# SBUF layout reordered: the per-phase overlay area moves ahead of the long-lived buffers and gets a fixed size, `STAGE`; the raw weight ring moves to the end; some buffers inside the phases change places

A Trainium2 kernel in raw Bass, reviewed for correctness before it was run.

## The reference

~~~python
import math
import jax, jax.numpy as jnp
from jax import lax
import numpy as np
D_MODEL = 1024
BATCH = 1
SEQ = 256
DEPTH = 1
HEAD_DIM = 64
FOX_HEADS = 8
DIFF_HEADS = 4
FOX_WIDTH = FOX_HEADS * HEAD_DIM
DIFF_WIDTH = DIFF_HEADS * 2 * HEAD_DIM
MIX_WIDTH = FOX_WIDTH + DIFF_WIDTH
IN_WIDTH = 3 * FOX_WIDTH + FOX_HEADS + 3 * DIFF_WIDTH
D_FF = ((8 * D_MODEL // 3 + 255) // 256) * 256
BLOCK_Q = 128
EPS = 1e-6
def _rms(x, g):
    xf = x.astype(jnp.float32)
    y = xf * lax.rsqrt(jnp.mean(xf * xf, axis=-1, keepdims=True) + EPS)
    return (y * g.astype(jnp.float32)).astype(x.dtype)
def _to_blocks(t):
    b, h, s = t.shape[:3]
    nb = s // BLOCK_Q
    t = t.reshape((b, h, nb, BLOCK_Q) + t.shape[3:])
    return jnp.moveaxis(t, 2, 0)
def _from_blocks(t):
    nb, b, h, bq, d = t.shape
    return jnp.moveaxis(t, 0, 2).reshape(b, h, nb * bq, d)
def _fox_attention(q, k, v, log_f):
    s_len = q.shape[2]
    scale = 1.0 / math.sqrt(q.shape[-1])
    cum = jnp.cumsum(log_f, axis=-1)
    key_pos = jnp.arange(s_len)
    starts = jnp.arange(s_len // BLOCK_Q) * BLOCK_Q
    def one_block(args):
        qi, ci, st = args
        s = jnp.einsum('bhqd,bhkd->bhqk', qi, k, preferred_element_type=jnp.float32) * scale
        s = s + ci[..., :, None] - cum[..., None, :]
        qpos = st + jnp.arange(BLOCK_Q)
        mask = key_pos[None, :] <= qpos[:, None]
        p = jax.nn.softmax(jnp.where(mask, s, -jnp.inf), axis=-1)
        return jnp.einsum('bhqk,bhkd->bhqd', p.astype(v.dtype), v)
    out = lax.map(one_block, (_to_blocks(q), _to_blocks(cum), starts))
    return _from_blocks(out)
def _diff_attention(q1, q2, k1, k2, v, lam, slopes):
    s_len = q1.shape[2]
    scale = 1.0 / math.sqrt(q1.shape[-1])
    key_pos = jnp.arange(s_len)
    starts = jnp.arange(s_len // BLOCK_Q) * BLOCK_Q
    def one_block(args):
        q1i, q2i, st = args
        qpos = st + jnp.arange(BLOCK_Q)
        dist = (qpos[:, None] - key_pos[None, :]).astype(jnp.float32)
        alibi = -slopes[:, None, None] * dist
        mask = dist >= 0
        s1 = jnp.einsum('bhqd,bhkd->bhqk', q1i, k1, preferred_element_type=jnp.float32) * scale + alibi
        s2 = jnp.einsum('bhqd,bhkd->bhqk', q2i, k2, preferred_element_type=jnp.float32) * scale + alibi
        p = (jax.nn.softmax(jnp.where(mask, s1, -jnp.inf), axis=-1)
             - lam * jax.nn.softmax(jnp.where(mask, s2, -jnp.inf), axis=-1))
        return jnp.einsum('bhqk,bhkd->bhqd', p.astype(v.dtype), v)
    out = lax.map(one_block, (_to_blocks(q1), _to_blocks(q2), starts))
    return _from_blocks(out)
def _modulate(x, g, shift, scale):
    return _rms(x, g) * (1.0 + scale[:, None, :]) + shift[:, None, :]
def first_inputs(seed: int = 0) -> dict:
    key = jax.random.key(seed)
    ks = jax.random.split(key, 20)
    f32 = jnp.float32
    nrm = lambda k, shape, s: jax.random.normal(k, shape, f32) * s
    d = D_MODEL
    return {
        "x": nrm(ks[0], (BATCH, SEQ, d), 1.0),
        "c": nrm(ks[1], (BATCH, d), 1.0),
        "ln1_g": 1.0 + nrm(ks[2], (DEPTH, d), 0.02),
        "ln2_g": 1.0 + nrm(ks[3], (DEPTH, d), 0.02),
        "w_ada": nrm(ks[4], (DEPTH, d, 6 * d), 0.5 * d ** -0.5),
        "b_ada": nrm(ks[5], (DEPTH, 6 * d), 0.02),
        "w_in": nrm(ks[6], (DEPTH, d, IN_WIDTH), d ** -0.5),
        "b_f": 1.5 + nrm(ks[7], (DEPTH, FOX_HEADS), 0.1),
        "fox_qk_g": 1.0 + nrm(ks[8], (DEPTH, 2, HEAD_DIM), 0.02),
        "diff_qk_g": 1.0 + nrm(ks[9], (DEPTH, 2, HEAD_DIM), 0.02),
        "diff_lam": nrm(ks[10], (DEPTH, 4, HEAD_DIM), 0.1),
        "diff_norm_g": 1.0 + nrm(ks[11], (DEPTH, 2 * HEAD_DIM), 0.02),
        "w_out": nrm(ks[12], (DEPTH, MIX_WIDTH, d), MIX_WIDTH ** -0.5),
        "w_gate": nrm(ks[13], (DEPTH, d, D_FF), d ** -0.5),
        "w_up": nrm(ks[14], (DEPTH, d, D_FF), d ** -0.5),
        "w_down": nrm(ks[15], (DEPTH, D_FF, d), D_FF ** -0.5),
    }
def first_block(x, c, ln1_g, ln2_g, w_ada, b_ada, w_in, b_f, fox_qk_g, diff_qk_g,
              diff_lam, diff_norm_g, w_out, w_gate, w_up, w_down):
    b, s, d = x.shape
    cond = jax.nn.silu(c)
    slopes = 2.0 ** (-8.0 * jnp.arange(1, DIFF_HEADS + 1, dtype=jnp.float32) / DIFF_HEADS)
    splits = np.cumsum([FOX_WIDTH, FOX_WIDTH, FOX_WIDTH, FOX_HEADS,
                        DIFF_WIDTH, DIFF_WIDTH]).tolist()
    for l in range(DEPTH):
        mod = cond @ w_ada[l] + b_ada[l]
        sh1, sc1, g1, sh2, sc2, g2 = jnp.split(mod, 6, axis=-1)
        h = _modulate(x, ln1_g[l], sh1, sc1)
        u = h @ w_in[l]
        fq, fk, fv, fg, dq, dk, dv = jnp.split(u, splits, axis=-1)
        heads = lambda t, n, hd: t.reshape(b, s, n, hd).transpose(0, 2, 1, 3)
        fq = _rms(heads(fq, FOX_HEADS, HEAD_DIM), fox_qk_g[l, 0])
        fk = _rms(heads(fk, FOX_HEADS, HEAD_DIM), fox_qk_g[l, 1])
        fv = heads(fv, FOX_HEADS, HEAD_DIM)
        log_f = jax.nn.log_sigmoid(fg.astype(jnp.float32) + b_f[l].astype(jnp.float32))
        log_f = log_f.transpose(0, 2, 1)
        fox_out = _fox_attention(fq, fk, fv, log_f)
        dq = dq.reshape(b, s, DIFF_HEADS, 2, HEAD_DIM).transpose(0, 2, 3, 1, 4)
        dk = dk.reshape(b, s, DIFF_HEADS, 2, HEAD_DIM).transpose(0, 2, 3, 1, 4)
        dq = _rms(dq, diff_qk_g[l, 0])
        dk = _rms(dk, diff_qk_g[l, 1])
        dv = heads(dv, DIFF_HEADS, 2 * HEAD_DIM)
        lam_init = 0.8 - 0.6 * math.exp(-0.3 * l)
        lv = diff_lam[l].astype(jnp.float32)
        lam = jnp.exp(jnp.sum(lv[0] * lv[1])) - jnp.exp(jnp.sum(lv[2] * lv[3])) + lam_init
        diff_out = _diff_attention(dq[:, :, 0], dq[:, :, 1], dk[:, :, 0], dk[:, :, 1], dv, lam, slopes)
        diff_out = _rms(diff_out, diff_norm_g[l]) * (1.0 - lam_init)
        mixed = jnp.concatenate([
            fox_out.transpose(0, 2, 1, 3).reshape(b, s, FOX_WIDTH),
            diff_out.transpose(0, 2, 1, 3).reshape(b, s, DIFF_WIDTH)], axis=-1)
        x = x + g1[:, None, :] * (mixed @ w_out[l])
        h2 = _modulate(x, ln2_g[l], sh2, sc2)
        y = (jax.nn.silu(h2 @ w_gate[l]) * (h2 @ w_up[l])) @ w_down[l]
        x = x + g2[:, None, :] * y
    return x
PLE_DIM = 256
SGU_CHUNK = 128
SGU_GROUPS = 8
SGU_WIDTH = D_MODEL
SGU_GROUP_DIM = SGU_WIDTH // SGU_GROUPS
ATT_HEADS = 16
ATT_WIDTH = ATT_HEADS * HEAD_DIM
MOBA_BLOCK = 256
MOBA_TOPK = 3
Q_CHUNK = 64
REL_BUCKETS = 32
REL_MAX_DIST = 1024
D_FF_2 = 4 * D_MODEL
SPLITS = (SGU_WIDTH, SGU_WIDTH, ATT_WIDTH, ATT_WIDTH, ATT_WIDTH, D_MODEL, D_MODEL)
IN_COLS = sum(SPLITS)
def rms_norm(x, g):
    xf = x.astype(jnp.float32)
    y = xf * lax.rsqrt(jnp.mean(xf * xf, axis=-1, keepdims=True) + EPS)
    return (y * g.astype(jnp.float32)).astype(x.dtype)
def layer_norm(x, g, b):
    xf = x.astype(jnp.float32)
    mu = jnp.mean(xf, axis=-1, keepdims=True)
    xc = xf - mu
    y = xc * lax.rsqrt(jnp.mean(xc * xc, axis=-1, keepdims=True) + EPS)
    return (y * g.astype(jnp.float32) + b.astype(jnp.float32)).astype(x.dtype)
def rel_bucket(dist):
    n = jnp.maximum(dist, 0)
    max_exact = REL_BUCKETS // 2
    nf = jnp.maximum(n, max_exact).astype(jnp.float32)
    large = max_exact + (jnp.log(nf / max_exact) / math.log(REL_MAX_DIST / max_exact)
                         * (REL_BUCKETS - max_exact)).astype(jnp.int32)
    large = jnp.minimum(large, REL_BUCKETS - 1)
    return jnp.where(n < max_exact, n, large)
def sgu_mixer(u, v, w_s, b_s, ln_g, ln_b):
    B, S, _ = u.shape
    nc = S // SGU_CHUNK
    v = layer_norm(v, ln_g, ln_b)
    vg = v.reshape(B, nc, SGU_CHUNK, SGU_GROUPS, SGU_GROUP_DIM)
    causal = jnp.tril(jnp.ones((SGU_CHUNK, SGU_CHUNK), dtype=bool))
    w = jnp.where(causal, w_s, 0).astype(v.dtype)
    mixed = jnp.einsum('gts,bnsgc->bntgc', w, vg) + b_s.T[None, None, :, :, None].astype(v.dtype)
    return u * mixed.reshape(B, S, SGU_WIDTH)
_gather_blocks = jax.vmap(jax.vmap(lambda blocks, idx: blocks[idx]))
def moba_attention(q, k, v, rel_bias):
    B, H, S, dh = q.shape
    nb = S // MOBA_BLOCK
    topk = min(MOBA_TOPK, nb)
    kb = k.reshape(B, H, nb, MOBA_BLOCK, dh)
    vb = v.reshape(B, H, nb, MOBA_BLOCK, dh)
    k_mean = jnp.mean(kb.astype(jnp.float32), axis=3).astype(k.dtype)
    scale = dh ** -0.5
    table = rel_bias.T
    h_idx = jnp.arange(H)[None, :, None, None, None]
    pos_in_block = jnp.arange(MOBA_BLOCK)
    n_chunks = S // Q_CHUNK
    q_chunks = q.reshape(B, H, n_chunks, Q_CHUNK, dh).transpose(2, 0, 1, 3, 4)
    n_sel = topk * MOBA_BLOCK
    def one_chunk(args):
        c, q_c = args
        q_pos = c * Q_CHUNK + jnp.arange(Q_CHUNK)
        own = (c * Q_CHUNK) // MOBA_BLOCK
        gate = jnp.einsum('bhqd,bhnd->bhqn', q_c, k_mean).astype(jnp.float32)
        gate = jnp.where(jnp.arange(nb) < own, gate, -jnp.inf)
        _, sel = lax.top_k(gate, topk)
        sel_valid = sel < own
        k_sel = _gather_blocks(kb, sel)
        v_sel = _gather_blocks(vb, sel)
        s_sel = jnp.einsum('bhqd,bhqkmd->bhqkm', q_c, k_sel).astype(jnp.float32) * scale
        k_pos_sel = sel[..., None] * MOBA_BLOCK + pos_in_block
        dist_sel = q_pos[:, None, None] - k_pos_sel
        s_sel = s_sel + table[h_idx, rel_bucket(dist_sel)].astype(jnp.float32)
        s_sel = jnp.where(sel_valid[..., None], s_sel, -jnp.inf)
        k_own = lax.dynamic_index_in_dim(kb, own, axis=2, keepdims=False)
        v_own = lax.dynamic_index_in_dim(vb, own, axis=2, keepdims=False)
        s_own = jnp.einsum('bhqd,bhmd->bhqm', q_c, k_own).astype(jnp.float32) * scale
        dist_own = q_pos[:, None] - (own * MOBA_BLOCK + pos_in_block)[None, :]
        s_own = s_own + table[:, rel_bucket(dist_own)].astype(jnp.float32)
        s_own = jnp.where(dist_own >= 0, s_own, -jnp.inf)
        s_all = jnp.concatenate([s_sel.reshape(B, H, Q_CHUNK, n_sel), s_own], axis=-1)
        probs = jax.nn.softmax(s_all, axis=-1).astype(v.dtype)
        p_sel = probs[..., :n_sel].reshape(B, H, Q_CHUNK, topk, MOBA_BLOCK)
        p_own = probs[..., n_sel:]
        return (jnp.einsum('bhqkm,bhqkmd->bhqd', p_sel, v_sel)
                + jnp.einsum('bhqm,bhmd->bhqd', p_own, v_own))
    out = lax.map(one_chunk, (jnp.arange(n_chunks), q_chunks))
    return out.transpose(1, 2, 0, 3, 4).reshape(B, H, S, dh)
def second_inputs(seed: int = 0) -> dict:
    key = jax.random.key(seed)
    ks = jax.random.split(key, 20)
    f32 = jnp.float32
    nrm = lambda k, shape, s: jax.random.normal(k, shape, f32) * s
    L = DEPTH
    return {
        "x": nrm(ks[0], (BATCH, SEQ, D_MODEL), 1.0),
        "p": nrm(ks[1], (DEPTH, BATCH, SEQ, PLE_DIM), 1.0),
        "norm_mix_g": 1.0 + nrm(ks[2], (L, D_MODEL), 0.05),
        "w_in": nrm(ks[3], (L, D_MODEL, IN_COLS), D_MODEL ** -0.5),
        "w_sgu_spatial": nrm(ks[4], (L, SGU_GROUPS, SGU_CHUNK, SGU_CHUNK), SGU_CHUNK ** -0.5),
        "b_sgu_spatial": 1.0 + nrm(ks[5], (L, SGU_GROUPS, SGU_CHUNK), 0.1),
        "ln_v_g": 1.0 + nrm(ks[6], (L, SGU_WIDTH), 0.05),
        "ln_v_b": nrm(ks[7], (L, SGU_WIDTH), 0.02),
        "rel_bias": nrm(ks[8], (REL_BUCKETS, ATT_HEADS), 0.5),
        "w_out": nrm(ks[9], (L, D_MODEL, D_MODEL), D_MODEL ** -0.5),
        "norm_ffn_g": 1.0 + nrm(ks[10], (L, D_MODEL), 0.05),
        "w_ff1": nrm(ks[11], (L, D_MODEL, D_FF_2), D_MODEL ** -0.5),
        "w_ff2": nrm(ks[12], (L, D_FF_2, D_MODEL), D_FF_2 ** -0.5),
        "norm_ple_g": 1.0 + nrm(ks[13], (L, D_MODEL), 0.05),
        "w_ple_gate": nrm(ks[14], (L, D_MODEL, D_MODEL), D_MODEL ** -0.5),
        "w_ple_proj": nrm(ks[15], (L, PLE_DIM, D_MODEL), PLE_DIM ** -0.5),
        "norm_final_g": 1.0 + nrm(ks[16], (D_MODEL,), 0.05),
    }
def second_block(x, p, norm_mix_g, w_in, w_sgu_spatial, b_sgu_spatial, ln_v_g, ln_v_b, rel_bias,
              w_out, norm_ffn_g, w_ff1, w_ff2, norm_ple_g, w_ple_gate, w_ple_proj, norm_final_g):
    B, S, _ = x.shape
    offsets = np.cumsum(SPLITS)[:-1].tolist()
    for i in range(DEPTH):
        h = rms_norm(x, norm_mix_g[i])
        proj = h @ w_in[i]
        za_u, za_v, q, k, v_att, g_a, g_b = jnp.split(proj, offsets, axis=-1)
        y_a = sgu_mixer(jax.nn.gelu(za_u), jax.nn.gelu(za_v), w_sgu_spatial[i], b_sgu_spatial[i],
                        ln_v_g[i], ln_v_b[i])
        heads = lambda t: t.reshape(B, S, ATT_HEADS, HEAD_DIM).transpose(0, 2, 1, 3)
        y_b = moba_attention(heads(q), heads(k), heads(v_att), rel_bias)
        y_b = y_b.transpose(0, 2, 1, 3).reshape(B, S, ATT_WIDTH)
        merged = jax.nn.sigmoid(g_a) * y_a + jax.nn.sigmoid(g_b) * y_b
        x = x + merged @ w_out[i]
        h = rms_norm(x, norm_ffn_g[i])
        x = x + jnp.square(jax.nn.relu(h @ w_ff1[i])) @ w_ff2[i]
        gate = jax.nn.sigmoid(rms_norm(x, norm_ple_g[i]) @ w_ple_gate[i])
        x = x + gate * (p[i] @ w_ple_proj[i])
    return rms_norm(x, norm_final_g)
def setup_inputs(seed=0):
    out = dict(first_inputs(seed))
    for name, value in second_inputs(seed + 1).items():
        if name != "x":
            out[name + "_2"] = value
    return out
def reference(
    x, c, ln1_g, ln2_g, w_ada, b_ada, w_in, b_f, fox_qk_g, diff_qk_g, diff_lam, diff_norm_g,
    w_out, w_gate, w_up, w_down, p_2, norm_mix_g_2, w_in_2, w_sgu_spatial_2, b_sgu_spatial_2,
    ln_v_g_2, ln_v_b_2, rel_bias_2, w_out_2, norm_ffn_g_2, w_ff1_2, w_ff2_2, norm_ple_g_2,
    w_ple_gate_2, w_ple_proj_2, norm_final_g_2,
):
    x = first_block(
        x, c, ln1_g, ln2_g, w_ada, b_ada, w_in, b_f, fox_qk_g, diff_qk_g, diff_lam, diff_norm_g,
        w_out, w_gate, w_up, w_down,
    )
    return second_block(
        x, p_2, norm_mix_g_2, w_in_2, w_sgu_spatial_2, b_sgu_spatial_2, ln_v_g_2, ln_v_b_2,
        rel_bias_2, w_out_2, norm_ffn_g_2, w_ff1_2, w_ff2_2, norm_ple_g_2, w_ple_gate_2,
        w_ple_proj_2, norm_final_g_2,
    )
_drawn_inputs = setup_inputs
def setup_inputs(seed=0):
    import zlib
    import numpy as np
    out = dict(_drawn_inputs(seed))
    spreads = {}
    factors = {'ln1_g': 8.0,
     'ln2_g': 8.0,
     'b_f': 8.0,
     'fox_qk_g': 8.0,
     'diff_qk_g': 8.0,
     'diff_lam': 3.128,
     'diff_norm_g': 25.732,
     'ln_v_g_2': 41.912,
     'ln_v_b_2': 64.0,
     'norm_ple_g_2': 200.0,
     'norm_mix_g_2': 8.0,
     'b_sgu_spatial_2': 8.0,
     'rel_bias_2': 27.093,
     'norm_ffn_g_2': 8.0,
     'p_2': 8.0,
     'w_ple_gate_2': 8.0,
     'w_ple_proj_2': 8.0}
    for name, (base, spread) in spreads.items():
        noise = np.random.default_rng([zlib.crc32(name.encode()), seed]).standard_normal(out[name].shape)
        drawn = base * np.exp(spread * noise) if base else spread * noise
        out[name] = __import__('jax').numpy.asarray(drawn.astype(out[name].dtype))
    for name, factor in factors.items():
        out[name] = (out[name] * factor).astype(out[name].dtype)
    return out
~~~

## The kernel before

This version passed the check below.

Parts that the change does not touch are left out, as marked.

~~~python
from contextlib import ExitStack
from math import exp as _exp
import numpy as np
import concourse.bass as bass
from concourse import mybir
F32 = mybir.dt.float32
F32R = mybir.dt.float32r
ALU = mybir.AluOpType
ACT = mybir.ActivationFunctionType
AX = mybir.AxisListType.X
P = 128
D = 1024
S = 256
TB = S // P
KC = D // P
HD = 64
FOX, DIFF, MOBA = 8, 4, 16
GATE = HD + FOX
W = 512
DFF = 2816
DFF2 = 4096
EPS = 1e-6
MASKED = -1e30
BUCKETS = 32
LAM_INIT = 0.8 - 0.6 * _exp(0.0)
SKEW = 384
RAW, SPL = 5, 3
C_ID, C_MASK, C_ALIBI, C_HOT = 0, 128, 384, 1408
C_ALL = C_HOT + SKEW
V_LN1, V_B1, V_LN2, V_MIX, V_FFN, V_PLE, V_BS, V_QK, V_DN = 0, 8, 24, 32, 40, 48, 56, 64, 68
V_ALL = 69
V_EARLY = V_LN2
V_C = V_ALL + 3
PAIRS = FOX // 2 + DIFF + MOBA // 2
FOX_P, DIFF_P = FOX // 2, DIFF
BETWEEN = {"fox": (2, 1, 2, 1, 2), 1: (2, 1, 2, 1, 1), 2: (3, 1, 1, 0, 1), 3: (2, 0, 2, 0, 1),
           "diff": (2, 0, 1, 0, 1), 7: (1, 0, 1, 0, 2),
           "moba": (2, 0, 1, 0, 1), 8: (2, 0, 1, 0, 0), 15: (2, 1, 1, 1, 1)}
def kind_of(u):
    return "fox" if u < FOX_P else "diff" if u < FOX_P + DIFF_P else "moba"
def plan():
    tiles, slabs, order = [], [], []
    def tile(name, n, chunks, operand, width=W):
        tiles.append(dict(name=name, n=n, K=chunks, operand=operand, width=width))
        return len(tiles) - 1
    def slab(T, weight, col, k0, chunks=4, width=W):
        s = len(slabs)
        slabs.append(dict(weight=weight, row=k0 * P, chunks=chunks, col=col, cols=width))
        return [("piece", dict(T=T, k=k0 + j, slab=s, off=j * width, first=j == 0, last=j == chunks - 1))
                for j in range(chunks)]
    def whole(name, n, weight, col, operand, width=W):
        T = tile(name, n, KC, operand, width)
        return slab(T, weight, col, 0, 4, width) + slab(T, weight, col, 4, 4, width) + [("evac", T)]
    def long(name, n, weight, operand, chunks):
        T = tile(name, n, chunks, operand)
        out = []
        for k0 in range(0, chunks, 4):
            out += slab(T, weight, n * W, k0, min(4, chunks - k0))
        return out + [("evac", T)]
    def halves(name, weight, col, operand, ahead, between, after=()):
        Ts = [tile(name, n, KC, operand) for n in range(2)]
        out = slab(Ts[0], weight, col, 0) + ahead + slab(Ts[1], weight, col + W, 0) + between
        for n, T in enumerate(Ts):
            out += slab(T, weight, col + n * W, 4) + [("evac", T)] + (after[n] if after else [])
        return out
    def insert(items, *at):
        out = list(items)
        for pos, steps in sorted(at, reverse=True, key=lambda x: x[0]):
            out[pos:pos] = steps
        return out
    def attention(us, filler, late=()):
        filler = list(filler)
        def fill(n):
# ... lines 74 to 106 left out
    def column(j):
        return [("col", j), ("part0", j)]
    def rows(j):
        return [("chunk", j), ("rows", j)]
# ... lines 111 to 113 left out
    for j in range(KC):
        slabs.append(dict(weight="w_in", row=j * P, chunks=1, col=0, cols=2 * W))
        pair = [("piece", dict(T=fox[n], k=j, slab=j, off=n * W, first=n == 0, last=n == 1)) for n in range(2)]
        if j < KC - 2:
# ... lines 118 to 133 left out
    tail += insert(fill, *[(j, [ada[10 + j]]) for j in range(8)])
    order += [("scores", 0), ("heads", 1), ("lam", 0)] + tail[:3]
    tail = tail[3:]
    order += attention(list(range(FOX_P + DIFF_P)), tail, ada[18:20] + [("grow", 0)])
    order += [("diffnorm", 0)] + ada[20:21] + turns("diff", 0, (0, 1)) + ada[21:22]
    order += slab(wo[0], "w_out", 0, 4) + [("evac", wo[0])]
    order += insert(slab(wo[1], "w_out", W, 4), (1, [("sums", (1, 0))])) + [("evac", wo[1]), ("sums", (1, 1))] + ada[22:24]
    order += [("mod", 2), ("norm", 1)]
    order += turns("norm", 1, (0, 1)) + parts("norm", 1, (0, 1)) + turns("norm", 1, (2, 3)) + parts("norm", 1, (2, 3))
    late = []
# ... lines 144 to 170 left out
    most = slab(wo[0], "w_out_2", 0, 0) + slab(wo[1], "w_out_2", W, 0)
    order += attention(list(range(FOX_P + DIFF_P, PAIRS)), gates, most[:3])
    order += [("merge", 1)] + most[3:6] + turns("merge", 1, (0, 1)) + most[6:]
    order += slab(wo[0], "w_out_2", 0, 4) + [("evac", wo[0])]
    order += insert(slab(wo[1], "w_out_2", W, 4), (2, [("sums", (3, 0)), *turns("norm", 3, (0, 1))]))
    order += [("evac", wo[1]), ("sums", (3, 1)), ("norm", 3)]
    order += halves("ff1", "w_ff1_2", 0, "h", turns("norm", 3, (2, 3)), [])
    turns2 = [turns("hid2", n, (0, 1)) for n in range(DFF2 // W)]
    for n in range(2, DFF2 // W):
        now = whole("ff1", n, "w_ff1_2", n * W, "h")
        order += insert(now, (4, turns2[n - 1] if n > 2 else turns2[0] + turns2[1]))
    order += insert(long("ff2", 0, "w_ff2_2", "hid", DFF2 // P), (4, turns2[-1]), (10, [("pT", 0)]))
    order += insert(long("ff2", 1, "w_ff2_2", "hid", DFF2 // P), (6, [("sums", (4, 0)), *turns("norm", 4, (0, 1))]))
    for n in (0, 1):
        order += long("ple_proj", n, "w_ple_proj_2", "p", 2) + [[("sums", (4, 1)), ("norm", 4)], []][n]
# ... lines 186 to 206 left out
TILES, SLABS, ORDER, TURNS = plan()
assert [p["slab"] for kind, p in ORDER if kind == "piece" and p["first"]] == list(range(len(SLABS)))
LAST_SLAB = {p["T"]: p["slab"] for kind, p in ORDER if kind == "piece"}
STREAM = [it for it in ORDER if it[0] in ("split", "ada", "chunk")]
STREAM_AT = {it: n for n, it in enumerate(STREAM)}
def transfers(it):
    return 2 if it[0] == "chunk" else 1
def spread(ap, n):
    return bass.AP(tensor=ap.tensor, offset=ap.offset, ap=[list(d) for d in ap.ap] + [[0, n]])
def backwards(ap):
    d = [list(x) for x in ap.ap]
    step, n = d[-1]
    return bass.AP(tensor=ap.tensor, offset=ap.offset + step * (n - 1), ap=d[:-1] + [[-step, n]])
def twice(ap):
    d = [list(d) for d in ap.ap]
    return bass.AP(tensor=ap.tensor, offset=ap.offset, ap=[d[0], [0, TB], d[1]])
def slabs_before(step, operand):
    n = 0
    for it in ORDER:
        if it == step:
            return n
        if it[0] == "piece" and it[1]["last"] and TILES[it[1]["T"]]["operand"] == operand:
            n = it[1]["slab"] + 1
    raise ValueError(step)
def turned_head(u, i):
    k = kind_of(u)
    if k == "fox":
        return 2 * u + i
    if k == "diff":
        return FOX + u - FOX_P
    return FOX + DIFF + 2 * (u - FOX_P - DIFF_P) + i
def pair_of_turned(j):
    if j < FOX:
        return j // 2
    if j < FOX + DIFF:
        return FOX_P + j - FOX
    return FOX_P + DIFF_P + (j - FOX - DIFF) // 2
def build(nc, A, out):
    ctx = ExitStack()
    with ctx:
        def sem(name):
            return ctx.enter_context(nc.semaphore(name))
        def sb(name, shape, dt=F32, where=None):
            return (where or ctx).enter_context(nc.sbuf_tensor(name, shape, dt))
        PS = ctx.enter_context(nc.psum_tensor("PS", [P, 8, W], F32))
        skew = nc.dram_tensor("skew_dram", [MOBA, SKEW], F32, kind="Internal")
        raw = sb("raw", [P, RAW, 4 * W])
        whi = sb("whi", [P, SPL, 4 * W], F32R)
        wlo = sb("wlo", [P, SPL, 4 * W], F32R)
        hT = sb("hT", [P, 2, KC, S], F32R)
        qT = sb("qT", [P, 2, 2, S], F32R)
        gk = ExitStack()
        kT = sb("kT", [P, 2, 2, S], F32R, gk)
        gk.close()
        pin = sb("pin", [P, TB, W])[:, :, 0:2 * P]
        x = sb("x", [P, TB, D])
        con = sb("con", [P, C_ALIBI])
        identr = sb("identr", [P, P], F32R)
        col = sb("col", [P, V_C + KC])
        cond32 = sb("cond32", [P, KC, 32])
        sel = sb("sel", [P, 1])
        lam = sb("lam", [P, 6])
        expo = sb("expo", [P, 16])
        mod = sb("mod", [P, 3, W])
        nmax = sb("nmax", [P, 2 * PAIRS, TB])
        lsum = sb("lsum", [P, 2 * PAIRS, TB])
        rinv = sb("rinv", [P, 2 * PAIRS, TB])
        nss = sb("nss", [P, 6, TB, 2])
        nrs = sb("nrs", [P, 6, TB])
        nrs2 = sb("nrs2", [P, 6, TB])
        ident = con[:, C_ID:C_ID + P]
        mask = con[:, C_MASK:C_MASK + 2 * P]
        g = ExitStack()
        tok1 = sb("tok1", [P, 6, TB, W], F32, g)
        sq = sb("sq", [P, TB, W], F32, g)
        gg = ExitStack()
        aff1 = sb("aff1", [P, 2, S], F32, gg)
        gg.close()
        mixT = sb("mixT", [P, 2, KC, S], F32R, g)
        alibi = sb("alibi", [P, DIFF, 2 * P], F32, g)
        AB = sb("AB", [P, 4, KC], F32, g)
        wfg = tok1[:, 5].rearrange("p t w -> p (t w)")[:, 0:KC * GATE].rearrange("p (k h) -> p k h", k=KC)
        wfgs = sb("wfgs", [P, 2, KC, GATE], F32R, g)
        bf = sb("bf", [GATE, 1], F32, g)
        fgt = sb("fgt", [GATE, 4, S], F32, g)
        ones = sb("ones", [GATE, S], F32, g)
        valT = sb("valT", [P, S], F32, g)
        cumq = sb("cumq", [P, TB, FOX], F32, g)
        ncum = sb("ncum", [P, 2, S], F32R, g)
        hss = sb("hss", [P, 4, TB * 8], F32, g)
        hrs = sb("hrs", [P, 4, TB * 8], F32, g)
        dss = sb("dss", [P, TB * DIFF], F32, g)
        drs = sb("drs", [P, TB * DIFF], F32, g)
        od = tok1[:, 1]
        g1row = tok1[:, 0].rearrange("p t w -> p (t w)")
        gg = ExitStack()
        vec = sb("vec", [V_ALL, P], F32, gg)
        crow = sb("crow", [KC, P], F32, gg)
        lamb = sb("lamb", [P, 4, HD], F32, gg)
        lprod = sb("lprod", [P, 2, HD], F32, gg)
        cond = sb("cond", [P, 2, KC], F32, gg)
        hot = sb("hot", [BUCKETS + 1, SKEW], F32, gg)
        table = sb("table", [BUCKETS + 1, MOBA], F32, gg)
        relrow = sb("relrow", [MOBA, SKEW], F32, gg)
        gg.close()
        gg = ExitStack()
        _ = sb("setup_space", [P, 1472], F32, gg)
        xn1 = sb("xn1", [P, TB, D], F32, gg)
        gg.close()
        gg = ExitStack()
        _ = sb("relrow_space", [P, 1024], F32, gg)
        sc1 = sb("sc1", [P, 2, 2, 3 * P], F32, gg)
        pt1 = sb("pt1", [P, 2, 3 * P], F32, gg)
        mcum = sb("mcum", [P, 2, 3 * P], F32, gg)
        gg.close()
        g.close()
        g = ExitStack()
        hidT1 = sb("hidT1", [P, 2, DFF // P, S], F32R, g)
        hid1 = sb("hid1", [P, 2, TB, W], F32, g)
        th1 = sb("th1", [P, TB, W], F32, g)
        xnb = sb("xnb", [P, TB, D], F32, g)
        affb = sb("affb", [P, 4, S], F32, g)
        g2row = sb("g2row", [P, D], F32, g)
        tmpb = affb[:, :, :].rearrange("p c s -> p (c s)").rearrange("p (t w) -> p t w", t=TB)
        g.close()
        g = ExitStack()
        tok2 = sb("tok2", [P, 3, TB, D], F32, g)
        ub = sb("ub", [P, TB, D], F32, g)
        vb = sb("vb", [P, TB, D], F32, g)
        toep = sb("toep", [P, MOBA, 2 * P], F32, g)
        sc2 = sb("sc2", [P, 2, 2, 3 * P], F32, g)
        pt2 = sb("pt2", [P, 2, 3 * P], F32, g)
        wsT = sb("wsT", [P, 8, P], F32, g)
        ws = sb("ws", [P, 8, P], F32, g)
        th2 = ws[:, :, :].rearrange("p g s -> p (g s)").rearrange("p (t w) -> p t w", t=TB)
        ybT = wsT[:, 0:2, :].rearrange("p g s -> p (g s)")
        bn = sb("bn", [P, TB, 2, 6], F32, g)
        mv = sb("mv", [P, TB, 2], F32, g)
        vrs = sb("vrs", [P, TB], F32, g)
        lngb = toep[:, 0:8, :].rearrange("p h k -> p (h k)").rearrange("p (a d) -> p a d", a=2)
        g.close()
        g = ExitStack()
        hid2 = sb("hid2", [P, 2, TB, W], F32, g)
        gg = ExitStack()
        hidT2 = sb("hidT2", [P, 2, DFF2 // P, S], F32R, gg)
        gg.close()
        pp = sb("pp", [P, TB, D], F32, g)
        gfin = sb("gfin", [P, D], F32, g)
        fin = sb("fin", [P, TB, D], F32, g)
        thp = sb("thp", [P, 2, TB, W], F32, g)
        pT = qT[:, :]
        g.close()
        raw_in = [sem(f"raw_in{i}") for i in range(RAW)]
        hi_made = sem("hi_made")
        lo_made = sem("lo_made")
        rows_done = sem("rows_done")
        ada_used = sem("ada_used")
        gemm_done = sem("gemm_done")
        cond_in = sem("cond_in")
        early_in = sem("early_in")
        early_ps = sem("early_ps")
        early_col = sem("early_col")
        first_done = sem("first_done")
        vec_in = sem("vec_in")
        x_in = sem("x_in")
        setup_in = sem("setup_in")
        late_bias_in = sem("late_bias_in")
        rows_ps = sem("rows_ps")
        row_in = sem("row_in")
        col_ps = sem("col_ps")
        sel_made = sem("sel_made")
        ab0_made = sem("ab0_made")
        aff_made = sem("aff_made")
        part_hi = sem("part_hi")
        part_lo = sem("part_lo")
        sums0_made = sem("sums0_made")
        gate_w_in = sem("gate_w_in")
        alibi_in = sem("alibi_in")
        c_ps = sem("c_ps")
        c_col = sem("c_col")
        vec_ps = sem("vec_ps")
        col_made = sem("col_made")
        cond_th = sem("cond_th")
        cond_made = sem("cond_made")
        zeroed = sem("zeroed")
        rel_ps = sem("rel_ps")
        rel_row = sem("rel_row")
        rel_out = sem("rel_out")
        rel_in = sem("rel_in")
        table_set = sem("table_set")
        lam_dot = sem("lam_dot")
        lam_exp = sem("lam_exp")
        lam_made = sem("lam_made")
        mod_in = sem("mod_in")
        mod_T = sem("mod_T")
        ab_made = sem("ab_made")
        g_ps = sem("g_ps")
# ... lines 404 to 499 left out
        def landed(eng, it):
            n = STREAM_AT[it]
            eng.wait_ge(raw_in[n % RAW], 16 * sum(transfers(STREAM[m]) for m in range(n % RAW, n + 1, RAW)))
            return n % RAW
        def bank0(T):
            return 2 * (T % 2)
# ... lines 506 to 537 left out
        def row_of(j):
            return mod[:, 0, j % 2 * 256:(j % 2 + 1) * 256]
        def turn_of(key):
            kind, n, h = key
# ... lines 542 to 546 left out
            if kind == "diff":
                return od[:, :, c], ((od_made, 1),), mixT, 4 + 2 * h
            if kind == "merge":
                return tok2[:, 0, :, n * W + h * 2 * P:n * W + (h + 1) * 2 * P], ((merged, n + 1),), hT, 4 * n + 2 * h
            if kind == "hid":
                return hid1[:, n % 2, :, c], ((hid_in, n + 1),), hidT1, 4 * n + 2 * h
            return hid2[:, n % 2, :, c], ((hid2_in, n + 1),), hidT2, 4 * n + 2 * h
        def is_affine(key):
            return key[0] == "norm" and key[1] == 1
# ... lines 556 to 558 left out
        def gain_of(key, c):
            kind, n, h = key
            if kind == "norm" and n >= 2:
                v = (V_MIX, V_FFN, V_PLE)[n - 2] + 2 * h + c
                return col[:, v:v + 1]
            if kind == "diff":
                return col[:, V_ALL + 2:V_ALL + 3]
            return 0.5 if kind == "merge" else None
        def heads_of(u):
# ... lines 568 to 572 left out
            c = (u if k == "fox" else u - FOX_P) * P
            gq, gk = (V_ALL, V_QK + 1) if k == "fox" else (V_ALL + 1, V_QK + 3)
            return (tok1[:, j, :, c:c + P], tok1[:, j + 1, :, c:c + P],
                    col[:, gq:gq + 1], col[:, gk:gk + 1], (qk_ready, 2 if k == "fox" else 4))
        def scores_sb(u):
            return (sc2 if kind_of(u) == "moba" else sc1)[:, u % 2]
# ... lines 579 to 586 left out
        def squares_of(n, t, h):
            if n in (3, 4):
                return mod[:, t, :]
            return (None, xnb, xnb, None, None, fin)[n][:, t, h * W:(h + 1) * W]
        NSETUP = 6
        NROWS = 10
        QB = ((0, P), (P, 3 * P))
        block = ctx.enter_context(nc.Block())
        @block.sync
        def _(sp):
            sp.dma_start(crow[:, :], A["c"].rearrange("a (r q) -> (a r) q", q=P)).then_inc(cond_in, 16)
            sp.dma_start(con[:, C_ID:C_ID + P], A["constants"][:, C_ID:C_ID + P]).then_inc(cond_in, 16)
            for n, it in enumerate(STREAM):
                if it == ("chunk", 0):
# ... lines 601 to 611 left out
                elif it == ("split", 2):
                    for r in (0, HD):
                        sp.dma_start(wfg[:, :, r:r + FOX], A["w_in"][0, :, 3 * W:3 * W + FOX].rearrange("(c p) h -> p c h", p=P)
                                     ).then_inc(gate_w_in, 16)
                if n >= RAW:
                    kind, i = STREAM[n - RAW]
                    if kind == "ada":
                        sp.wait_ge(ada_used, i - KC + 1)
# ... lines 620 to 623 left out
                if it[0] == "chunk":
                    dst = raw[:, n % RAW, :].rearrange("p (k a c) -> p k a c", k=KC, a=2)
                    for a in range(2):
                        c = a * D + it[1] * P
                        sp.dma_start(dst[:, :, a, :], A["w_ada"][0, :, c:c + P].rearrange("(k p) c -> p k c", p=P)
                                     ).then_inc(raw_in[n % RAW], 16)
                    continue
                if it[0] == "ada":
                    pack, k = divmod(it[1], KC)
                    w, dst = A["w_ada"], raw[:, n % RAW, :]
                    src = w[0, k * P:(k + 1) * P, pack * 4 * W:(pack + 1) * 4 * W]
                else:
                    m = SLABS[it[1]]
                    src = A[m["weight"]][0, m["row"]:m["row"] + m["chunks"] * P,
                                         m["col"]:m["col"] + m["cols"]].rearrange("(c p) n -> p c n", p=P)
                    dst = slab_view(raw, n % RAW, it[1]).rearrange("p (c n) -> p c n", c=m["chunks"])
                sp.dma_start(dst, src).then_inc(raw_in[n % RAW], 16)
            for n in range(2 * TB):
                t, h = divmod(n, 2)
# ... lines 643 to 647 left out
        def _(pe):
# ... lines 649 to 677 left out
            def operand(T, k, t):
                name = TILES[T]["operand"]
                big = hidT1 if TILES[T]["K"] == DFF // P else hidT2
                src = {"h": hT, "mix": mixT, "p": pT, "hid": big}[name]
                return src[:, 0, k, t * P:(t + 1) * P], src[:, 1, k, t * P:(t + 1) * P]
            for it in ORDER:
# ... lines 684 to 721 left out
                elif kind == "cond":
                    pe.wait_ge(cond_in, 32)
                    pe.transpose(PS[:, 5, 0:KC], crow[:, :], ident[0:KC, 0:KC]).then_inc(c_ps, 1)
                    reader[5] = [(c_col, 1)]
                elif kind == "early":
                    pe.wait_ge(early_in, 32)
                    take(5)
                    pe.transpose(PS[:, 5, 0:V_EARLY], vec[0:V_EARLY, :], ident[0:V_EARLY, 0:V_EARLY]).then_inc(early_ps, 1)
                    reader[5] = [(early_col, 1)]
                elif kind == "rows":
# ... lines 732 to 736 left out
                    for k in range(KC):
                        r = 32 * (k % 4)
                        last = pe.matmul(PS[r:r + 32, b, 0:256], cond32[:, k, :], raw[:, slot, k * 256:(k + 1) * 256],
                                         start=k < 4, stop=k >= 4)
                    last.then_inc(rows_ps, 1)
                    reader[b] = [(row_in, i + 1)]
                elif kind == "xT":
# ... lines 744 to 747 left out
                    for t in range(TB):
                        pe.transpose(PS[:, b, t * P:(t + 1) * P], xn1[:, t, i * P:(i + 1) * P], ident)
                    reader[b] = [(aff_made, i + 1)]
                elif kind == "col":
                    pe.wait_ge(row_in, i + 1)
                    if i == 0:
                        pe.wait_ge(sel_made, 1)
                    for a in range(2):
                        last = pe.matmul(PS[:, chunk_bank(i), S + a:S + a + 1], row_of(i)[:, a * P:(a + 1) * P], sel[:, :],
                                         start=True, stop=True)
                    last.then_inc(col_ps, 1)
                elif kind == "vectors":
                    pe.wait_ge(vec_in, 16 * NROWS)
                    take(5)
                    pe.transpose(PS[:, 5, 0:V_ALL], vec[:, :], ident[0:V_ALL, 0:V_ALL]).then_inc(vec_ps, 1)
                    reader[5] = [(col_made, 1)]
                elif kind == "relbias":
# ... lines 765 to 769 left out
                elif kind == "ada":
# ... lines 771 to 774 left out
                    for j in range(4):
                        last = pe.matmul(PS[32 * j:32 * j + 32, 7, :], cond32[:, k, :],
                                         raw[:, slot, j * W:(j + 1) * W], start=(k == 0), stop=(k == KC - 1))
                    if k == KC - 1:
                        reader[7] = [(mod_in, pack)]
                    last.then_inc(ada_used, 1)
                elif kind == "mod":
                    for n, pk in enumerate((1, 2)):
                        pe.wait_ge(mod_in, pk)
                        take(4 + n)
                        for c in range(4):
                            last = pe.transpose(PS[:, 4 + n, c * P:(c + 1) * P], mod[:, pk, c * P:(c + 1) * P], ident)
                    last.then_inc(mod_T, 1)
                    reader[4] = reader[5] = [(ab_made, 1)]
                elif kind == "grow":
# ... lines 790 to 792 left out
                    for j in range(2):
                        r = 32 * (2 * i + j)
                        last = pe.matmul(PS[:, b + j, :], ident[:, r:r + 1].to_broadcast([P, P]), mod[:, 1 + i, :],
                                         start=True, stop=True)
                    last.then_inc(g_ps, 1)
                    reader[b] = reader[b + 1] = [((g1_row, g2_row)[i], 1)]
                elif kind == "turn":
# ... lines 800 to 805 left out
                    for c in range(2):
                        for t in range(TB):
                            o = c * S + t * P
                            last = pe.transpose(PS[:, b, o:o + P], src[:, t, c * P:(c + 1) * P], ident)
                    last.then_inc(turned, 1)
                    reader[b] = [(turn_lo, q + 1)]
# ... lines 812 to 822 left out
                elif kind == "cum":
                    take(5)
                    pe.wait_ge(cum_made, 1)
                    for t in range(TB):
                        last = pe.transpose(PS[:, 5, t * FOX:(t + 1) * FOX], fgt[0:FOX, 3, t * P:(t + 1) * P],
                                            ident[0:FOX, 0:FOX])
                    last.then_inc(cumq_ps, 1)
                    reader[5] = [(cumq_in, 1)]
                elif kind == "heads":
# ... lines 832 to 835 left out
                    for n, src in enumerate((q, k)):
                        for t in range(TB):
                            last = pe.transpose(PS[:, b, n * S + t * P:n * S + (t + 1) * P], src[:, t, :], ident)
                    last.then_inc(heads_ps, 1)
                    reader[b] = [(heads_lo, i + 1)]
                elif kind == "scores":
# ... lines 842 to 848 left out
                    for t, (c0, c1) in enumerate(QB):
                        picks = kind_of(u) == "fox"
                        for m, (qp, kp) in enumerate(((0, 0), (0, 1), (1, 0))):
                            for n, r in enumerate(rows):
                                last = pe.matmul(PS[:, 5 + n, c0:c1], qT[r, slot, qp, t * P:(t + 1) * P],
                                                 kT[r, slot, kp, 0:c1 - c0], start=m == 0, stop=m == 2 and not picks)
                                if (t, m) == (1, 2) and not picks:
                                    last.then_inc(score_ps, 1)
                        for part in range(2 * picks):
                            for n, r in enumerate(rows):
                                pick = identr[r, n * HD + 2 * u + n:n * HD + 2 * u + n + 1].to_broadcast([HD, P])
                                last = pe.matmul(PS[:, 5 + n, c0:c1], pick, ncum[r, part, 0:c1 - c0], start=False,
                                                 stop=part == 1)
# ... lines 862 to 865 left out
                elif kind == "probsT":
# ... lines 867 to 877 left out
                    for m, c in enumerate((0, P, 2 * P)):
                        last = pe.transpose(PS[:, probs_bank(u, n), m * P:(m + 1) * P], src[:, n, c:c + P], ident)
                    last.then_inc(probs_ps, 1)
                    reader[probs_bank(u, n)] = [(probs_sb, j + 1)]
# ... lines 882 to 911 left out
                elif kind == "back":
# ... lines 913 to 915 left out
                    for t in range(TB):
                        last = pe.transpose(PS[:, 4, t * P:(t + 1) * P], ybT[:, t * P:(t + 1) * P], ident)
                    last.then_inc(back_ps, 1)
                    reader[4] = [(yb_in, m + 1)]
                elif kind == "spatial":
                    pe.wait_ge(ws_low, 1)
                    take(4, 5)
                    for gr in range(8):
                        last = pe.transpose(PS[:, 4 + gr // 4, (gr % 4) * P:(gr % 4 + 1) * P], ws[:, gr, :], ident)
                    last.then_inc(ws_ps, 1)
                    reader[4] = reader[5] = [(ws_T, 1)]
# ... lines 927 to 937 left out
                elif kind == "pT":
                    pe.wait_ge(p_in, 16)
                    take(4)
                    for c in range(2):
                        for t in range(TB):
                            last = pe.transpose(PS[:, 4, c * S + t * P:c * S + (t + 1) * P],
                                                pin[:, t, c * P:(c + 1) * P], ident)
                    last.then_inc(p_ps, 1)
                    reader[4] = [(p_lo, 1)]
        @block.scalar
        def _(act):
# ... lines 949 to 952 left out
            def squares(n, h):
# ... lines 954 to 957 left out
                for t in range(TB):
                    act.wait_ge(x_done, 2 * (2 * n - 2 + h) + t + 1)
                    act.activation(squares_of(n, t, h), x[:, t, h * W:(h + 1) * W], ACT.Square,
                                   accum_out=nss[:, n, t, h:h + 1]).then_inc(sums_made, 1)
            for it in ORDER:
                kind, i = it
                if kind == "split":
                    slot = landed(act, it)
                    if slabs_under(i):
                        act.wait_ge(gemm_done, slabs_under(i))
                    act.activation(split_view(whi, i), slab_view(raw, slot, i), ACT.Copy).then_inc(hi_made, 1)
                elif kind == "sums0":
                    act.wait_ge(x_in, 16)
                    act.activation(xn1[:, 0, :], x[:, 0, :], ACT.Square, accum_out=nss[:, 0, 0, 0:1]).then_inc(sums0_made, 1)
                elif kind == "rows":
                    act.wait_ge(rows_ps, i + 1)
# ... lines 974 to 979 left out
                elif kind == "cond":
                    act.wait_ge(c_col, 1)
                    act.activation(cond[:, 0, :], col[:, V_C:V_C + KC], ACT.Tanh, scale=0.5).then_inc(cond_th, 1)
                elif kind == "setup":
                    act.wait_ge(zeroed, 1)
                    act.wait_ge(gate_w_in, 32)
                    act.activation(wfgs[:, 0], wfg[:, :, :], ACT.Copy).then_inc(wfg_hi, 1)
                elif kind == "lam":
                    act.wait_ge(lam_dot, 1)
                    act.activation(lam[:, 2:4], lam[:, 0:2], ACT.Exp).then_inc(lam_exp, 1)
                elif kind == "grow":
                    act.wait_ge(g_ps, i + 1)
# ... lines 992 to 996 left out
                elif kind == "norm" and i < 2:
                    act.wait_ge(norm_rs, i + 1)
                    act.activation((xn1, xnb)[i][:, 0, :], x[:, 0, :], ACT.Copy, scale=nrs[:, i, 0:1]).then_inc(xn_act, 1)
                elif kind == "part" or kind == "turn" and not is_affine(i):
                    q = TURNS[i]
# ... lines 1002 to 1030 left out
                elif kind == "heads":
# ... lines 1032 to 1036 left out
                    act.activation(qT[:, slot, 0, :], PS[:, heads_bank(u), 0:S], ACT.Copy, scale=gq)
                    act.activation(kT[:, slot, 0, :], PS[:, heads_bank(u), S:2 * S], ACT.Copy, scale=gk).then_inc(heads_hi, 1)
                elif kind == "scores":
                    sc = scores_sb(i)
                    for n in range(2):
                        a = 2 * i + n
                        for t, (c0, c1) in enumerate(QB):
                            act.wait_ge(smax, 2 * a + t + 1)
                            act.activation(sc[:, n, c0:c1], sc[:, n, c0:c1], ACT.Exp, bias=nmax[:, a, t:t + 1],
                                           scale=-1.0, accum_out=lsum[:, a, t:t + 1]).then_inc(exp_done, 1)
                elif kind == "probsT":
                    u, n = i
# ... lines 1049 to 1053 left out
                elif kind == "values":
                    u, kd = i, kind_of(i)
                    act.wait_ge(value_ps, u + 1)
                    if kd == "fox":
# ... lines 1058 to 1060 left out
                        act.wait_ge(value_in, u + 1)
                        act.activation(mixT[:, 0, u, :], valT[:, :], ACT.Copy).then_inc(mix_hi, 1)
                    elif kd == "moba":
                        m = u - FOX_P - DIFF_P
# ... lines 1065 to 1084 left out
                elif kind == "evac":
                    T = i
# ... lines 1087 to 1140 left out
        def _(dve):
# ... lines 1142 to 1149 left out
            for it in ORDER:
# ... lines 1151 to 1158 left out
                elif kind == "cond":
                    dve.wait_ge(c_ps, 1)
                    dve.tensor_copy(col[:, V_C:V_C + KC], PS[:, 5, 0:KC]).then_inc(c_col, 1)
                    dve.tensor_reduce(sel[:, :], ident[:, 0:P:32], AX, ALU.add).then_inc(sel_made, 1)
                    dve.wait_ge(c_col, 1)
                    dve.wait_ge(cond_th, 1)
# ... lines 1165 to 1168 left out
                elif kind == "early":
                    dve.wait_ge(early_ps, 1)
                    dve.tensor_copy(col[:, 0:V_EARLY], PS[:, 5, 0:V_EARLY]).then_inc(early_col, 1)
                    dve.wait_ge(early_col, 1)
                    dve.tensor_scalar(col[:, V_B1 + KC:V_LN2], col[:, V_B1 + KC:V_LN2], 1.0, None, ALU.add
                                      ).then_inc(ab0_made, 1)
                elif kind == "sums0":
                    dve.wait_ge(x_in, 16)
                    dve.tensor_tensor_reduce(xn1[:, 1, :], x[:, 1, :], x[:, 1, :], 1.0, 0.0, ALU.mult, ALU.add,
                                             nss[:, 0, 1, 0:1]).then_inc(sums0_made, 1)
                elif kind == "col":
                    b = chunk_bank(i)
# ... lines 1181 to 1221 left out
                elif kind == "ada" and i % KC == KC - 1:
                    pack = i // KC
                    dve.wait_ge(ada_used, i - KC + 1)
                    dve.wait_ge(late_bias_in, 16 * 4)
                    dve.tensor_tensor(mod[:, pack, :], PS[:, 7, :], mod[:, pack, :], ALU.add).then_inc(mod_in, 1)
                elif kind == "mod":
                    dve.wait_ge(mod_T, 1)
# ... lines 1229 to 1322 left out
                elif kind == "scores":
# ... lines 1324 to 1326 left out
                    for n in range(2):
# ... lines 1328 to 1350 left out
                        for t, (c0, c1) in enumerate(QB):
# ... lines 1352 to 1354 left out
                            dve.tensor_tensor_reduce(made, score, bias[t], -1.0, 3e38,
                                                     ALU.add, ALU.min, nmax[:, a, t:t + 1]).then_inc(smax, 1)
                    for n in range(2):
                        a = 2 * u + n
# ... lines 1359 to 1436 left out
                elif kind == "evac":
                    T = i
# ... lines 1439 to 1498 left out
        def _(pool):
# ... lines 1500 to 1514 left out
            for it in ORDER:
# ... lines 1516 to 1525 left out
                elif kind == "final":
                    for t in range(TB):
                        c = slice(t, t + 1)
                        pool.wait_ge(sums_made, 4 * 4 + 2 + t + 1)
                        then(pool.tensor_tensor(nss[:, 5, c, 0], nss[:, 5, c, 0], nss[:, 5, c, 1], ALU.add))
                        inverse_root(nrs[:, 5, c], nss[:, 5, c, 0], D).then_inc(norm_rs, 1)
                elif kind == "norm":
                    n = i
# ... lines 1534 to 1546 left out
                    if n == 0:
# ... lines 1548 to 1551 left out
                        for r in (0, HD):
                            pool.dma_start(bf[r:r + FOX, :], A["b_f"].rearrange("a h -> h a")).then_inc(setup_in, 16)
                        pool.dma_start(con[:, C_MASK:C_ALIBI], A["constants"][:, C_MASK:C_ALIBI]).then_inc(setup_in, 16)
                    elif n == 2:
                        pool.wait_ge(gemm_done, slabs_before(("norm", 2), "hid"))
# ... lines 1557 to 1561 left out
                    elif n == 3:
                        pool.wait_ge(score_ps, 2 * PAIRS)
                        pool.dma_start(pin[:, :, :], A["p_2"][0, 0].rearrange("(t p) f -> p t f", p=P)).then_inc(p_in, 16)
                    elif n == 4:
                        pool.wait_ge(gemm_done, slabs_before(("norm", 4), "hid"))
# ... lines 1567 to 1578 left out
                elif kind == "layernorm":
                    pool.wait_ge(mv_made, 1)
                    then(pool.tensor_scalar(vrs[:, :], mv[:, :, 1], 1.0, EPS, ALU.mult, ALU.add))
                    pool.tensor_tensor(vrs[:, :], vrs[:, :], expo[:, 0:TB], ALU.pow).then_inc(vrs_made, 1)
                    pool.wait_ge(ln_in, 32)
                    for t in range(TB):
# ... lines 1585 to 1609 left out
_INS = ["x", "c", "ln1_g", "ln2_g", "w_ada", "b_ada", "w_in", "b_f", "fox_qk_g", "diff_qk_g", "diff_lam",
# ... lines 1611 to 1613 left out
def kernel(**inputs):
# ... lines 1615 to 1618 left out
    for name in _INS + ["constants"]:
        a = constants() if name == "constants" else np.ascontiguousarray(inputs[name])
        arrays[f"in_{name}"] = a
        args[name] = nc.dram_tensor(f"in_{name}", a.shape, mybir.dt.from_np(a.dtype), kind="ExternalInput").ap()
    result = nc.dram_tensor("out_x", (1, S, D), F32, kind="ExternalOutput").ap()
# ... lines 1624 to 1627 left out
~~~

## The change

The change separates the address map into a front part (`whi`, `wlo`, `hT`), one overlay area that all phases share, and a back part with the long-lived small buffers and `raw`. A `stage_space` tensor of `STAGE` words per partition reserves the overlay area after each phase has been laid out from the same start. `mixT` and `hidT2` go to the front of their phases, and the final buffers still reuse the memory of `hidT2`. Instructions, semaphores and the schedule stay as they were.

~~~diff
--- before.py
+++ after.py
@@ -24,8 +24,9 @@
 BUCKETS = 32
 LAM_INIT = 0.8 - 0.6 * _exp(0.0)
 SKEW = 384
 RAW, SPL = 5, 3
+STAGE = 18816
 C_ID, C_MASK, C_ALIBI, C_HOT = 0, 128, 384, 1408
 C_ALL = C_HOT + SKEW
 V_LN1, V_B1, V_LN2, V_MIX, V_FFN, V_PLE, V_BS, V_QK, V_DN = 0, 8, 24, 32, 40, 48, 56, 64, 68
 V_ALL = 69
@@ -249,41 +250,18 @@
         def sb(name, shape, dt=F32, where=None):
             return (where or ctx).enter_context(nc.sbuf_tensor(name, shape, dt))
         PS = ctx.enter_context(nc.psum_tensor("PS", [P, 8, W], F32))
         skew = nc.dram_tensor("skew_dram", [MOBA, SKEW], F32, kind="Internal")
-        raw = sb("raw", [P, RAW, 4 * W])
         whi = sb("whi", [P, SPL, 4 * W], F32R)
         wlo = sb("wlo", [P, SPL, 4 * W], F32R)
         hT = sb("hT", [P, 2, KC, S], F32R)
-        qT = sb("qT", [P, 2, 2, S], F32R)
-        gk = ExitStack()
-        kT = sb("kT", [P, 2, 2, S], F32R, gk)
-        gk.close()
-        pin = sb("pin", [P, TB, W])[:, :, 0:2 * P]
-        x = sb("x", [P, TB, D])
-        con = sb("con", [P, C_ALIBI])
-        identr = sb("identr", [P, P], F32R)
-        col = sb("col", [P, V_C + KC])
-        cond32 = sb("cond32", [P, KC, 32])
-        sel = sb("sel", [P, 1])
-        lam = sb("lam", [P, 6])
-        expo = sb("expo", [P, 16])
-        mod = sb("mod", [P, 3, W])
-        nmax = sb("nmax", [P, 2 * PAIRS, TB])
-        lsum = sb("lsum", [P, 2 * PAIRS, TB])
-        rinv = sb("rinv", [P, 2 * PAIRS, TB])
-        nss = sb("nss", [P, 6, TB, 2])
-        nrs = sb("nrs", [P, 6, TB])
-        nrs2 = sb("nrs2", [P, 6, TB])
-        ident = con[:, C_ID:C_ID + P]
-        mask = con[:, C_MASK:C_MASK + 2 * P]
         g = ExitStack()
+        mixT = sb("mixT", [P, 2, KC, S], F32R, g)
         tok1 = sb("tok1", [P, 6, TB, W], F32, g)
         sq = sb("sq", [P, TB, W], F32, g)
         gg = ExitStack()
         aff1 = sb("aff1", [P, 2, S], F32, gg)
         gg.close()
-        mixT = sb("mixT", [P, 2, KC, S], F32R, g)
         alibi = sb("alibi", [P, DIFF, 2 * P], F32, g)
         AB = sb("AB", [P, 4, KC], F32, g)
         wfg = tok1[:, 5].rearrange("p t w -> p (t w)")[:, 0:KC * GATE].rearrange("p (k h) -> p k h", k=KC)
         wfgs = sb("wfgs", [P, 2, KC, GATE], F32R, g)
@@ -345,18 +323,42 @@
         vrs = sb("vrs", [P, TB], F32, g)
         lngb = toep[:, 0:8, :].rearrange("p h k -> p (h k)").rearrange("p (a d) -> p a d", a=2)
         g.close()
         g = ExitStack()
+        hidT2 = sb("hidT2", [P, 2, DFF2 // P, S], F32R, g)
         hid2 = sb("hid2", [P, 2, TB, W], F32, g)
-        gg = ExitStack()
-        hidT2 = sb("hidT2", [P, 2, DFF2 // P, S], F32R, gg)
-        gg.close()
+        g.close()
+        g = ExitStack()
         pp = sb("pp", [P, TB, D], F32, g)
         gfin = sb("gfin", [P, D], F32, g)
         fin = sb("fin", [P, TB, D], F32, g)
         thp = sb("thp", [P, 2, TB, W], F32, g)
+        g.close()
+        _ = sb("stage_space", [P, STAGE])
+        qT = sb("qT", [P, 2, 2, S], F32R)
+        gk = ExitStack()
+        kT = sb("kT", [P, 2, 2, S], F32R, gk)
+        gk.close()
+        pin = sb("pin", [P, TB, W])[:, :, 0:2 * P]
+        x = sb("x", [P, TB, D])
+        con = sb("con", [P, C_ALIBI])
+        identr = sb("identr", [P, P], F32R)
+        col = sb("col", [P, V_C + KC])
+        cond32 = sb("cond32", [P, KC, 32])
+        sel = sb("sel", [P, 1])
+        lam = sb("lam", [P, 6])
+        expo = sb("expo", [P, 16])
+        mod = sb("mod", [P, 3, W])
+        nmax = sb("nmax", [P, 2 * PAIRS, TB])
+        lsum = sb("lsum", [P, 2 * PAIRS, TB])
+        rinv = sb("rinv", [P, 2 * PAIRS, TB])
+        nss = sb("nss", [P, 6, TB, 2])
+        nrs = sb("nrs", [P, 6, TB])
+        nrs2 = sb("nrs2", [P, 6, TB])
+        ident = con[:, C_ID:C_ID + P]
+        mask = con[:, C_MASK:C_MASK + 2 * P]
         pT = qT[:, :]
-        g.close()
+        raw = sb("raw", [P, RAW, 4 * W])
         raw_in = [sem(f"raw_in{i}") for i in range(RAW)]
         hi_made = sem("hi_made")
         lo_made = sem("lo_made")
         rows_done = sem("rows_done")
~~~

## The check

The check is the build for the chip, then a run in the instruction-level simulator with its race detector on. The run must end, and the outputs must be finite and agree with the reference within bounds. The ways it can end:

A. it passes
B. a data race: two accesses to the same memory (SBUF, PSUM or DRAM) that nothing orders, a PSUM bank conflict among them
C. a semaphore race: a wait that different increments can meet, or an increment or clear that is not ordered with a wait and can change what the wait sees
D. deadlock or hang: instructions wait on each other for ever, whether the build finds the cycle, the simulator stops, or the run times out
E. NaN or inf turns up in an output or on the way
F. wrong values: finite, but they differ from the reference by more than the check allows
G. a read of memory that was never written or still holds another tile's data, or an access out of bounds
H. the build refuses the kernel: no space, an operand or instruction that the hardware rules do not allow, or a check of the builder such as low-precision accumulation
I. the chip stops the program with an error

## The review, before the run

No instruction or semaphore changes, so every increment and wait count stays as in the passing version. What can break is aliasing: memory that was private and now has a second owner. All sizes below are fp32 words per partition, counted from the end of `hT`.

**Extent of each phase against `STAGE = 18816`**
- hidT1 phase: 11264 + 2048 + 1024 + 2048 + 1024 + 1024 = 18432. It fits.
- tok2 phase: 6144 + 2048 + 2048 + 4096 + 1536 + 768 + 1024 + 1024 + 30 = 18718. It fits, and rounded up to a multiple of 128 it gives exactly 18816.
- hidT2 phase: 16384 + 2048 = 18432. It fits.
- First phase, persistent part: `mixT` 4096, `tok1` 6144, `sq` 1024, `alibi` 1024, `AB` 32, `wfgs` 1152, `bf` 1, `fgt` 1024, `ones` 256, `valT` 256, `cumq` 16, `ncum` 512, `hss` and `hrs` 128, `dss` and `drs` 16. The sum is 15681.
- Its last group adds `relrow_space` 1024, `sc1` 1536, `pt1` 768 and `mcum` 768, and ends at **19777**. That is 961 words past `STAGE`.

**Place that deserves the least trust: `_ = sb("stage_space", [P, STAGE])`, then `qT`**
`qT` occupies 18816 to 19840. `pt1` occupies 18241 to 19009, so `pt1[:, 1, 191:384]` lies on `qT[:, 0, 0, 0:193]`. `mcum` occupies 19009 to 19777, which is `qT` words 193 to 961, in both slots and both parts. Before the change the first phase was allocated last and nothing lay behind it, so no wait was needed.

These buffers are live together in fox attention, and `qT` and `pt1` in diff attention too. ScalarE fills `qT` with `act.activation(qT[:, slot, 0, :], ...)`, and TensorE reads `qT[r, slot, qp, ...]` for scores. Meanwhile the score path writes its mask/bias tile in `mcum` and its probability tile in `pt1`.

The schedule starts `("scores", 0), ("heads", 1)`, so the next pair's queries sit in `qT` while the current pair is being normalised. The visible `smax`, `exp_done` and `score_ps` chains protect score buffers and PSUM. They were not written to order `pt1` or `mcum` writes against TensorE reads of `qT`. Even where an order happens to exist, live queries are overwritten. `xn1` (17153 to 19201) also runs into `qT`, but it is dead before the first heads.

**Second doubtful place: `aff1` and `alibi`**
`aff1` (512) used to share the start of `mixT`, which is written much later. Now `mixT` is in front and `aff1` lies on 11264 to 11776, the first half of `alibi`. The `alibi` load is in omitted lines. As it previously had private memory in the first phase, it probably starts early with no wait on the part conversions that read `aff1`. That would be a second unordered pair.

**Checked and found safe**
- Capacity: about 33367 + 18816 = 52183 words, below the roughly 208 KiB that the Trainium skill (SBUF) calls usable. The old layout needed about 53144.
- `pp`, `gfin`, `fin` and `thp` cover words 0 to 7168 of `hidT2`, as before, so the old waits still apply.
- `hid2` now lies on the tail of `pt2`, on `wsT` and on most of `ws`. These are finished before the merge, output projection, norm 3 and ff1 chain that leads to its first write.
- `hidT1` still covers exactly `mixT`, `tok1` and `sq`. `g1row` in `tok1[:, 0]` is finished with before hid turns begin.
- `kT` and `pin` still share one place, guarded by `pool.wait_ge(score_ps, 2 * PAIRS)`.
- `raw` at the end overlaps nothing. PSUM banks are untouched.

The race detector should report the `qT` overlap or the `aff1`/`alibi` overlap before values are compared. If every such pair happened to be ordered, live queries would still be overwritten.

Chances: A 5%, B 82%, C 1%, D 1%, E 2%, F 6%, G 1%, H 2%, I 0%.

Forecast: B

## The result

The version failed with a data race.

~~~text
RaceCondition: Single-core race (core 0)
WRITE(pt1) without proper synchronization with prior op READ(qT) which is DVE instruction #120, but this WRITE is only synchronized with DVE instructions through #112.
Prior Instruction I-6678 : DVE TensorScalarPtr wait:S[heads_hi]>=3 out=[dt.float32r@qT_set+256:[[1024, 128], [1, 256]]] in=[dt.float32@PS_set+2048:[[4096, 128], [1, 256]], dt.float32@col_set+69:[[80, 128], [1, 1]], dt.float32@qT_set:[[1024, 128], [1, 256]]] op0=AluOpType.mult reverse0=False op1=AluOpType.subtract reverse1=False apply_transpose=False is_tensor_scalar_addr=False is_scalar_tensor_tensor=True is_tensor_tensor_scan=False negate_second_output=False 
Current Instruction I-5487 : ACT Activation wait:S[probs_ps]>=2 out=[dt.float32@pt1_set+384:[[768, 128], [1, 384]]] in=[dt.float32@PS_set+3072:[[4096, 128], [1, 384]], 0, 1, 0] func=ActivationFunctionType.Copy  update:S[probs_sb]++1
~~~

## The repair

A later version passed the same check. Against the failing version:

~~~diff
--- before.py
+++ after.py
@@ -19,19 +19,19 @@
 W = 512
 DFF = 2816
 DFF2 = 4096
 EPS = 1e-6
 MASKED = -1e30
 BUCKETS = 32
 LAM_INIT = 0.8 - 0.6 * _exp(0.0)
 SKEW = 384
 RAW, SPL = 5, 3
-STAGE = 18816
+STAGE = 19820
 C_ID, C_MASK, C_ALIBI, C_HOT = 0, 128, 384, 1408
 C_ALL = C_HOT + SKEW
 V_LN1, V_B1, V_LN2, V_MIX, V_FFN, V_PLE, V_BS, V_QK, V_DN = 0, 8, 24, 32, 40, 48, 56, 64, 68
 V_ALL = 69
 V_EARLY = V_LN2
 V_C = V_ALL + 3
 PAIRS = FOX // 2 + DIFF + MOBA // 2
 FOX_P, DIFF_P = FOX // 2, DIFF
 BETWEEN = {"fox": (2, 1, 2, 1, 2), 1: (2, 1, 2, 1, 1), 2: (3, 1, 1, 0, 1), 3: (2, 0, 2, 0, 1),
~~~

## Why

**Fault.** `STAGE = 18816` is smaller than the largest phase it must cover. Every phase group is laid out from the end of `hT` and then closed. After that, `_ = sb("stage_space", [P, STAGE])` reserves the area, and `qT` is allocated right behind it.

In words per partition, the first phase's persistent buffers, `mixT` to `drs`, add up to 15681. Its last group adds `relrow_space` 1024, `sc1` 1536, `pt1` 768 and `mcum` 768, so it ends at 19777. That is 961 words past `STAGE`. The other phases end at 18432, 18718 and 18432, and the final buffers at 7168; all of these fit.

Without padding, `pt1[:, 1, :]` covers 18625 to 19009 and `qT` begins at 18816. The second half of `pt1` therefore shares 193 words with `qT[:, 0, 0, :]`.

**The message.** The prior instruction reads `qT_set` with 256 words at offset 0, and writes offset 256. This is DVE making the low part of the split queries: PSUM times the gain, minus the high part. Its gain `col_set+69` is `V_ALL`, the fox query gain.

It waits for `heads_hi` >= 3. The visible code adds one to `heads_hi` per heads step, so this is the third heads step.

The current instruction is ScalarE copying PSUM into `pt1_set+384`, 384 words, which is all of `pt1[:, 1, :]`. It waits for `probs_ps` >= 2. TensorE adds one per probsT step, so this is the second transposed probability tile.

The two steps belong to different trips of the attention pipeline: queries for a later pair are prepared while an earlier pair's probabilities are transposed. The write is ordered after DVE instruction #112 only, and the read is #120. Nothing needed to order them while `pt1` and `qT` had separate memory. In the earlier layout the overlay area came last in the address map, with nothing behind it.

`mcum`, at 19009 to 19777, covers `qT` words 193 to 961 by the same arithmetic. `xn1`, at 17153 to 19201, also reaches into `qT`. The report stopped at the `pt1` pair, so neither of these was shown to race.

**The repair.** Its only line is `STAGE = 19820`. That is 43 words beyond the computed 19777, so `qT` starts behind `mcum`. This removes the shared addresses and adds no wait, so it cures the fault and does not merely silence the check.

The total grows from 52183 to 53187 words. The roughly 208 KiB that the skill's SBUF page gives as usable is about 53200 words, so next to none are left.

All the other moves stay as they were, and that version passed. The new overlap of `aff1` with `alibi`, `hidT2` in front, and `raw` at the end were therefore not the cause of a failure in this check.

**Not settled.** The printed patterns are relative to each tensor, so the exact width of the overlap rests on the declared shapes and on little or no padding. The order of steps inside `attention` is left out. Whether TensorE read the overwritten queries in this run, and whether values would have gone wrong, is not run.

## On a chip

Yes, it could do harm: the two tensors share SBUF words, and the architecture page of the Trainium skill says that engines order themselves only through semaphores and that unsynchronised access to the same memory is a real hazard. A copy into `pt1` could replace the high part of a pair's queries before DVE or TensorE has read it, or a later query write could spoil probabilities still to be read. The overlap rests on the code and the race report; the wrong numbers themselves were not run.

## The review in hindsight

The review was right, in letter and in cause. The deciding step was adding up each phase against the reserve: "ends at **19777**. That is 961 words past `STAGE`." It then named the exact pair, `pt1[:, 1, 191:384]` over the first 193 words of `qT`, and the detector reported that pair.

Its account of the accesses missed one reader of `qT`. It wrote that the chains "were not written to order `pt1` or `mcum` writes against TensorE reads of `qT`". The reported reader is DVE, which reads the high part of `qT` to form the low part. The writer is ScalarE copying transposed probabilities out of PSUM.

The second suspicion did not hold. The review said the `alibi` load "probably starts early with no wait" on the readers of `aff1`, and gave it almost equal standing in its last paragraph. The later version keeps that overlap unchanged and passes, so the check reported no race on it. The relevant lines were left out, and the review did say so.

## What to carry to other kernels

When several buffer groups share one address range and a fixed-size reserve stands for it, add up every group to its end, nested groups included, and compare the largest with the reserve. If a phase runs past it, list which live buffers lie behind and which engines touch both, because waits written for separate memory need not order them. Moving an overlay from the end of memory to the middle removes the free space that hid its true size.
